# A change to a kernel

A Trainium2 kernel in Tile for eight cores. Each change is traced through the code before it is run; then its result is given, and at the end why.

## The inputs

From the reference program:

~~~python
D_MODEL = 1024
BATCH = 1
SEQ = 256
DEPTH = 1
D_RNN = 1024
RG_BLOCKS = 4
RG_BW = D_RNN // RG_BLOCKS
CONV_W = 4
RG_C = 8.0
N_HEADS = 16
N_KV = 4
HEAD_DIM = 64
HPG = N_HEADS // N_KV
CMP_LEN = 32
CMP_STRIDE = 16
CMP_HID = 256
SEL_LEN = 64
SEL_TOPN = 16
WINDOW = 512
Q_BLK = 64
D_FF = -(-8 * D_MODEL // (3 * 256)) * 256
EPS = 1e-6
FORCE_SCORE = 1e6
Q_W = N_HEADS * HEAD_DIM
KV_W = N_KV * HEAD_DIM
IN_SPLITS = (D_RNN, D_RNN, Q_W, KV_W, KV_W, KV_W, KV_W, KV_W, KV_W, 3 * N_HEADS, 2 * D_MODEL)
D_IN = sum(IN_SPLITS)
kernel_name = "hawk_nsa_parallel_gated_hybrid"
_drawn_inputs = setup_float32
def setup_float32(seed: int = 0) -> dict:
    key = jax.random.key(0)
    ks = jax.random.split(key, 32)
    f32 = jnp.float32
    L = DEPTH
    def nrm(k, shape, fan_in):
        return jax.random.normal(k, shape, f32) * (fan_in ** -0.5)
    a0 = jax.random.uniform(ks[8], (L, D_RNN), f32, 0.9, 0.999)
    return {
        "x": jax.random.normal(ks[0], (BATCH, SEQ, D_MODEL), f32),
        "norm1": 1.0 + 0.02 * jax.random.normal(ks[1], (L, D_MODEL), f32),
        "w_in": nrm(ks[2], (L, D_MODEL, D_IN), D_MODEL),
        "conv_w": nrm(ks[3], (L, CONV_W, D_RNN), CONV_W),
        "conv_b": 0.01 * jax.random.normal(ks[4], (L, D_RNN), f32),
        "rg_wa": nrm(ks[5], (L, RG_BLOCKS, RG_BW, RG_BW), RG_BW),
        "rg_ba": 0.01 * jax.random.normal(ks[6], (L, D_RNN), f32),
        "rg_wi": nrm(ks[7], (L, RG_BLOCKS, RG_BW, RG_BW), RG_BW),
        "rg_bi": 0.01 * jax.random.normal(ks[9], (L, D_RNN), f32),
        "rg_lambda": jnp.log(a0) - jnp.log1p(-a0),
        "q_norm": 1.0 + 0.02 * jax.random.normal(ks[10], (L, HEAD_DIM), f32),
        "k_norm": 1.0 + 0.02 * jax.random.normal(ks[11], (L, 3, HEAD_DIM), f32),
        "cmp_pos_k": 0.02 * jax.random.normal(ks[12], (L, CMP_LEN, HEAD_DIM), f32),
        "cmp_pos_v": 0.02 * jax.random.normal(ks[13], (L, CMP_LEN, HEAD_DIM), f32),
        "cmp_k_w1": nrm(ks[14], (L, CMP_LEN * HEAD_DIM, CMP_HID), CMP_LEN * HEAD_DIM),
        "cmp_k_w2": nrm(ks[15], (L, CMP_HID, HEAD_DIM), CMP_HID),
        "cmp_v_w1": nrm(ks[16], (L, CMP_LEN * HEAD_DIM, CMP_HID), CMP_LEN * HEAD_DIM),
        "cmp_v_w2": nrm(ks[17], (L, CMP_HID, HEAD_DIM), CMP_HID),
        "w_rg_out": nrm(ks[18], (L, D_RNN, D_MODEL), D_RNN),
        "w_nsa_out": nrm(ks[19], (L, Q_W, D_MODEL), Q_W),
        "w_o": nrm(ks[20], (L, D_MODEL, D_MODEL), D_MODEL),
        "norm2": 1.0 + 0.02 * jax.random.normal(ks[21], (L, D_MODEL), f32),
        "w_gate": nrm(ks[22], (L, D_MODEL, D_FF), D_MODEL),
        "w_up": nrm(ks[23], (L, D_MODEL, D_FF), D_MODEL),
        "w_down": nrm(ks[24], (L, D_FF, D_MODEL), D_FF),
    }
def setup_float32(seed=0):
    import zlib
    import numpy as np
    out = dict(_drawn_inputs(seed))
    spreads = {}
    factors = {'norm1': 6.776,
     'conv_b': 7.174,
     'rg_ba': 38.505,
     'rg_bi': 34.521,
     'q_norm': 8.0,
     'k_norm': 8.0,
     'cmp_pos_k': 41.208,
     'cmp_pos_v': 64.0,
     'norm2': 13.037}
    for name, (base, spread) in spreads.items():
        noise = np.random.default_rng([zlib.crc32(name.encode()), seed]).standard_normal(out[name].shape)
        drawn = base * np.exp(spread * noise) if base else spread * noise
        out[name] = __import__('jax').numpy.asarray(drawn.astype(out[name].dtype))
    for name, factor in factors.items():
        out[name] = (out[name] * factor).astype(out[name].dtype)
    return out
def setup_inputs():
    return {k: jnp.asarray(v).astype(jnp.bfloat16) for k, v in setup_float32(0).items()}
~~~

## The kernel

This version passes the check below. Parts that the changes do not touch are left out, as marked.

~~~python
import contextlib
import concourse.bass as bass
from concourse import mybir
from concourse.masks import make_identity
F32 = mybir.dt.float32
BF = mybir.dt.bfloat16
ALU = mybir.AluOpType
ACTF = mybir.ActivationFunctionType
AX = mybir.AxisListType
C8 = ("core_a", "core_b", "hbm")
C4 = ("core_a", "core_b")
GROUPS = [list(range(8))]
def input_shard_spec():
    return {
        "conv_w": (None, None, C4),
        "conv_b": (None, C4),
        "rg_wa": (None, C4, None, "hbm"),
        "rg_wi": (None, C4, None, "hbm"),
        "rg_ba": (None, C8),
        "rg_bi": (None, C8),
        "rg_lambda": (None, C8),
        "w_rg_out": (None, C8, None),
        "w_nsa_out": (None, C8, None),
# ... lines 24 to 27 left out
def kernel(tc, ins, outs):
    nc = tc.nc
    V, S, G, T, SP = nc.vector, nc.scalar, nc.gpsimd, nc.tensor, nc.sync
    x, w_in, out = ins["x"], ins["w_in"][0], outs[0]
    with (
        tc.sbuf_pool(name="cst", bufs=1) as cst,
        tc.sbuf_pool(name="wts", bufs=1) as wts,
        tc.sbuf_pool(name="act", bufs=1) as act,
        tc.sbuf_pool(name="tmp", bufs=2) as tmp,
# ... lines 37 to 39 left out
        tc.psum_pool(name="pc", bufs=1) as pool_c,
        contextlib.ExitStack() as stack,
    ):
        def ps(shape, dt=F32, name="p", tag="a"):
            pool = {"a": pool_a, "s": pool_s, "r": pool_r, "c": pool_c}[tag]
            return pool.tile(shape, dt, name=name, tag=tag)
        order = contextlib.ExitStack()
# ... lines 47 to 53 stand in the diff
        S.dma_start(out=xin[:, 1], in_=x[0, 128:256])
        S.dma_start(out=prow1[:], in_=ins["norm1"][0].rearrange("(k p) -> k p", p=128))
        S.dma_start(out=lamc[:], in_=ins["rg_lambda"][0].rearrange("(p o) -> p o", o=1))
        sp_pid = SP.snap(SP.partition_id())
        sp_grp = SP.snap(sp_pid // 2)
        ident = cst.tile([128, 128], BF, name="ident")
# ... lines 60 to 66 stand in the diff
        V.memset(wz[:], 0.0)
        def preload(func, after, name):
            d = cst.tile([128, 1], F32, name=name)
            S.activation(out=d[:], in_=after, func=func, scale=0.0, bias=1.0)
        def warm(n, tag="r"):
            p = ps([128, 512], name="pwarm", tag=tag)
# ... lines 73 to 87 stand in the diff
        w_nat = wts.tile([128, 8, 304], BF, name="w_nat")
        w_rx = wts.tile([128, 8, 256], BF, name="w_rx")
        w_ry = wts.tile([128, 8, 128], BF, name="w_ry")
# ... lines 91 to 120 stand in the diff
        w_o = wts.tile([128, 8, 1024], BF, name="w_o")
        SP.dma_start(out=w_o[:, 0:4], in_=ins["w_o"][0, 0:512].rearrange("(k p) n -> p k n", p=128))
        SP.dma_start(out=w_o[:, 4:8], in_=ins["w_o"][0, 512:1024].rearrange("(k p) n -> p k n", p=128))
        w_g = wts.tile([128, 8, 352], BF, name="w_g")
        SP.dma_start(out=w_g[:], in_=ins["w_gate"][0].rearrange("(k p) n -> p k n", p=128))
        w_u = wts.tile([128, 8, 352], BF, name="w_u")
        SP.dma_start(out=w_u[:], in_=ins["w_up"][0].rearrange("(k p) n -> p k n", p=128))
        w_d = wts.tile([128, 3, 1024], BF, name="w_d")
        SP.dma_start(out=w_d[:, 0:2, :], in_=ins["w_down"][0, 0:256].rearrange("(k p) n -> p k n", p=128))
        SP.dma_start(out=w_d[0:96, 2, :], in_=ins["w_down"][0, 256:352])
        mhalf = cst.tile([128, 8], F32, name="mhalf")
        V.memset(mhalf[:], -0.5)
        qz = act.tile([128, 4, 256], BF, name="qz")
        V.memset(qz[:], 0.0)
        perm = cst.tile([128, 128], BF, name="perm")
        V.tensor_copy(perm[:, 0:64], ident[:, 64:128])
        V.tensor_copy(perm[:, 64:128], ident[:, 0:64])
        bones = cst.tile([128, 2], BF, name="bones")
        V.memset(bones[:], 0.0)
        V.memset(bones[0:64, 0:1], 1.0)
        V.memset(bones[64:128, 1:2], 1.0)
        mask = cst.tile([128, 128], BF, name="mask")
# ... lines 143 to 149 stand in the diff
        S.activation(out=sq[:], in_=xin[:, 0, :], func=ACTF.Square, accum_out=ssx[:, 0:1])
        pTs = [ps([128, 2, 256], BF, name="pT", tag=t) for t in "sssr"]
        def x_trans(i):
            for k in range(8):
                T.transpose(pTs[k // 2][:, k % 2, i * 128:(i + 1) * 128], xin[:, i, k * 128:(k + 1) * 128], ident[:])
        def pT(k):
            return pTs[k // 2][:, k % 2, :]
# ... lines 157 to 168 stand in the diff
        eqk = act.tile([128, 2], F32, name="eqk")
        V.tensor_scalar(out=eqk[:], in0=ssx[:], scalar1=1e-6, scalar2=None, op0=ALU.mult)
        hT = act.tile([128, 8, 256], BF, name="hT")
        hL = act.tile([128, 8, 256], BF, name="hL")
        def projT(w, name, lo=False, tag="a"):
            p = ps([128, 256], name=name, tag=tag)
            for k in range(8):
                T.matmul(p[:], lhsT=w(k), rhs=hT[:, k, :], start=(k == 0), stop=(k == 7 and not lo))
            if lo:
# ... lines 178 to 205 stand in the diff
        ident2 = cst.tile([128, 32], BF, name="ident2")
        g2h = cst.tile([128, 8], F32, name="g2h")
        cm01 = cst.tile([128, 2, 2, 15], F32, name="cm01")
        cmb = cst.tile([128, 2, 2, 15], F32, name="cmb")
# ... lines 210 to 245 stand in the diff
            pqs = ps([128, 256], name="pqs")
            T.matmul(pqs[:], lhsT=perm[:], rhs=qz[:, 0, :], start=True, stop=False)
            T.matmul(pqs[:], lhsT=perm[:], rhs=qz[:, 3, :], start=False, stop=True)
            V.tensor_copy(qz[64:128, 1, :], pqs[64:128, :])
            S.copy(qz[0:64, 2, :], pqs[0:64, :])
        def q_rms():
            prq = ps([128, 4], name="prq")
            for i in range(2):
                T.matmul(prq[:, 2 * i:2 * i + 2], lhsT=qsq[:, i * 128:(i + 1) * 128], rhs=bones[:], start=True, stop=True)
            for i in range(2):
                V.tensor_scalar(out=rq0[:, 2 * i:2 * i + 2], in0=prq[:, 2 * i:2 * i + 2], scalar1=1.0 / 64,
                                scalar2=eqk[:, i:i + 1], op0=ALU.mult, op1=ALU.add)
        kT = act.tile([128, 256], BF, name="kT")
        vN = act.tile([128, 2, 128], BF, name="vN")
        gth = act.tile([128, 2, 48], F32, name="gth")
        ssk = act.tile([128, 4], F32, name="ssk")
        rk = act.tile([128, 4], F32, name="rk")
        gt = act.tile([128, 2, 3, 2], F32, name="gt")
        pns = []
        def nat(i):
            p = ps([128, 304], name="pnat", tag="s")
            for k in range(8):
                T.matmul(p[:], lhsT=hT[:, k, i * 128:(i + 1) * 128], rhs=w_nat[:, k, :], start=(k == 0), stop=False)
            for k in range(8):
                T.matmul(p[:, 0:128], lhsT=hL[:, k, i * 128:(i + 1) * 128], rhs=w_nat[:, k, 0:128], start=False, stop=(k == 7))
# ... lines 271 to 289 stand in the diff
            pk = ps([128, 256], BF, name="pk", tag="s")
            for i in range(2):
                T.transpose(pk[:, i * 128:(i + 1) * 128], kns[i][:], ident[:])
            V.tensor_scalar(out=kT[:], in0=pk[:], scalar1=gk[:, 0:1], scalar2=None, op0=ALU.mult)
        def gates():
            for i in range(2):
                V.tensor_scalar(out=gt[:, i], in0=gth[:, i, :].rearrange("p (b h) -> p b h", b=3)[:, :, bass.ds(v_pid * 2, 2)],
                                scalar1=0.5, scalar2=0.5, op0=ALU.mult, op1=ALU.add)
# ... lines 298 to 306 left out
        def scores():
            s0 = ps([128, 4, 128], name="s0", tag="s")
            sps.append(s0)
            for c in range(4):
                T.matmul(s0[:, c, :], lhsT=qz[:, c, 0:128], rhs=kT[:, 0:128], start=True, stop=False)
                T.matmul(s0[:, c, :], lhsT=ident[:], rhs=mask[:], start=False, stop=True)
            for h in range(2):
                s = ps([128, 2, 256], name="s1", tag="s")
                sps.append(s)
                for a in range(2):
                    T.matmul(s[:, a, :], lhsT=qz[:, 2 * h + a, 128:256], rhs=kT[:], start=True, stop=False)
                    T.matmul(s[:, a, 128:256], lhsT=ident[:], rhs=mask[:], start=False, stop=True)
        def smax(i, h):
            V.reduce_max(out=mx[:, i, 2 * h:2 * h + (4 if i == 0 else 2)], in_=sps[i + h][:], axis=AX.X)
            for g in ((0, 1) if i == 0 else (h,)):
                V.tensor_scalar(out=nb[:, i, 2 * g:2 * g + 2], in0=mx[:, i, 2 * g:2 * g + 2], scalar1=rq[:, i, g:g + 1],
                                scalar2=-1.0, op0=ALU.mult, op1=ALU.mult)
        def sexp(i, h):
            for a in range(2):
                c = 2 * h + a
                src = sps[0][:, c, :] if i == 0 else sps[1 + h][:, a, :]
                dst = P0[:, c, :] if i == 0 else P1[:, c, :]
                S.activation(out=dst, in_=src, func=ACTF.Exp, scale=rq[:, i, h:h + 1], bias=nb[:, i, c:c + 1],
                             accum_out=sums[:, i, c:c + 1])
# ... lines 331 to 339 left out
        def ptrans(i, h):
            if i == 0:
                pt0 = ps([128, 4, 128], BF, name="pt0", tag="s")
                for c in range(4):
                    T.transpose(pt0[:, c, :], P0[:, c, :], ident[:])
                V.tensor_copy(PT0[:], pt0[:])
            else:
                pt1 = ps([128, 2, 2, 128], BF, name="pt1", tag="s")
                for a in range(2):
                    for b in range(2):
                        T.transpose(pt1[:, a, b, :], P1[:, 2 * h + a, b * 128:(b + 1) * 128], ident[:])
                V.tensor_copy(PT1[:, 2 * h:2 * h + 2], pt1[:])
        xr = act.tile([128, 2, 256], BF, name="xr")
# ... lines 353 to 358 left out
        hs = act.tile([128, 256], F32, name="hs")
        zy = act.tile([128, 256], F32, name="zy")
        y2 = act.tile([128, 256], F32, name="y2")
        ua = act.tile([128, 256], BF, name="ua")
        rxs = []
        def rg_x(hf):
            p = projT(lambda k: w_rx[:, k, hf * 128:(hf + 1) * 128], "prx", tag="r")
            rxs.append(p)
        def rg_zx(hf):
            p = rxs[hf]
            V.tensor_tensor(out=zx[:, hf, 3:259], in0=p[:], in1=Rb[:], op=ALU.mult)
        def rg_conv(hf):
# ... lines 371 to 386 stand in the diff
                                   in1=xr[:, bass.ds(v_half, 1), :].rearrange("p o t -> p (o t)"), op0=ALU.add, op1=ALU.mult)
        def rg_sqrt():
            S.activation(out=m2[:], in_=m2[:], func=ACTF.Sqrt)
            preload(ACTF.Exp, m2[:, 1:2], "dm2")
        def rg_scan():
            V.memset(m2[:, 0:1], 1.0)
            V.tensor_tensor(out=u[:], in0=u[:], in1=m2[:], op=ALU.mult)
            V.tensor_tensor_scan(out=hs[:], data0=av[:], data1=u[:], initial=0.0, op0=ALU.mult, op1=ALU.add)
        SQC = 0.044715 ** 0.5
        GC = 0.7978845608028654
        def rg_y():
            p = projT(lambda k: w_ry[:, k, :], "pry", tag="r")
            V.tensor_tensor(out=zy[:], in0=p[:], in1=Rb[:], op=ALU.mult)
            S.activation(out=y2[:], in_=zy[:], func=ACTF.Square, scale=SQC)
            V.scalar_tensor_tensor(out=y2[:], in0=y2[:], scalar=1.0, in1=zy[:], op0=ALU.add, op1=ALU.mult)
        def rg_y2():
            S.activation(out=y2[:], in_=y2[:], func=ACTF.Tanh, scale=GC)
            V.scalar_tensor_tensor(out=zy[:], in0=y2[:], scalar=1.0, in1=zy[:], op0=ALU.add, op1=ALU.mult)
        def rg_u():
            V.scalar_tensor_tensor(out=ua[:], in0=zy[:], scalar=0.25, in1=hs[:], op0=ALU.mult, op1=ALU.mult)
        def out_proj(w, act_in, dst, tags):
            for n2 in range(4):
                p = ps([128, 2, 256], name="po", tag=tags[n2])
                for n in range(2):
                    T.matmul(p[:, n, :], lhsT=w[:, (2 * n2 + n) * 128:(2 * n2 + n + 1) * 128], rhs=act_in, start=True, stop=True)
                if n2 % 2 == 0:
                    V.tensor_copy(dst[:, 2 * n2:2 * n2 + 2, :], p[:])
                else:
                    S.copy(dst[:, 2 * n2:2 * n2 + 2, :], p[:])
        ya = act.tile([128, 8, 256], BF, name="ya")
# ... lines 417 to 423 stand in the diff
        sc = cb[:, 256:316].rearrange("p (a b c) -> p a b c", a=2, b=2)
        hidx = act.tile([128, 2, 2, 15], F32, name="hidx")
        hid2 = act.tile([128, 2, 2, 15], F32, name="hid2")
# ... lines 427 to 433 left out
        def strided(ap, hf):
            a0 = ap[:, hf:hf + 1]
            return bass.AP(a0.tensor, a0.offset, [list(a0.ap[0]), [2, 16], [16, 15]])
        cps = []
        def cmp_z(m):
            p = projT(lambda k: w_kv[:, k, m:m + 2].rearrange("p a b -> p (a b)"), "pkc")
            cps.append(p)
        def cmp_blk(m):
            for hf in range(2):
                p = cps[(m + hf) % 2]
                r = slice(64 * hf, 64 * hf + 64)
                V.tensor_tensor(out=blk[r, m, :, 0:15], in0=strided(p[r, :], hf), in1=strided(Rb[r, :], hf), op=ALU.mult)
        def cmp_hid(m):
            for c in range(2):
                for j in range(16):
                    T.matmul(hidps[:, m, c, :], lhsT=w_c1[:, m, j, c * 128:(c + 1) * 128], rhs=blk[:, m, j, :],
                             start=(j == 0), stop=(j == 15))
        def cmp_gelu(m):
            hx, h2_ = hidx[:, m], hid2[:, m]
            V.tensor_copy(hx, hidps[:, m, :, 15:16].to_broadcast([128, 2, 15]))
            V.tensor_tensor(out=hx, in0=hidps[:, m, :, 0:15], in1=hx, op=ALU.add)
            S.activation(out=h2_, in_=hx, func=ACTF.Square, scale=SQC)
        def cmp_gelu2(m):
            hx, h2_ = hidx[:, m], hid2[:, m]
            V.scalar_tensor_tensor(out=h2_, in0=h2_, scalar=1.0, in1=hx, op0=ALU.add, op1=ALU.mult)
            S.activation(out=h2_, in_=h2_, func=ACTF.Tanh, scale=GC)
            V.scalar_tensor_tensor(out=hidb[:, m], in0=h2_, scalar=1.0, in1=hx, op0=ALU.add, op1=ALU.mult)
        def cmp_w2(m):
            for c in range(2):
                T.matmul(pc2[0:15, m, :], lhsT=hidb[:, m, c, :], rhs=w_c2[:, m, c, :], start=(c == 0), stop=(c == 1))
            if m == 1:
                V.tensor_scalar(out=vc[0:15, :], in0=pc2[0:15, 1, :], scalar1=0.5, scalar2=None, op0=ALU.mult)
# ... lines 466 to 470 left out
        def cmp_s():
            T.matmul(pkt, lhsT=kcn[0:15, :], rhs=ident[0:15, 0:15], start=True, stop=True)
            V.tensor_scalar(out=kcT[0:64, :], in0=pkt, scalar1=gk[0:64, 1:2], scalar2=None, op0=ALU.mult)
            for i in range(2):
                for h in range(2):
                    T.matmul(sc[:, i, h, :], lhsT=qz[:, 2 * h, i * 128:(i + 1) * 128], rhs=kcT[:], start=True, stop=True)
        def b15(ap):
            return ap.unsqueeze(2).to_broadcast([128, 4, 15])
        def cmp_sm():
            V.tensor_tensor(out=e4[:], in0=sc.rearrange("p a b c -> p (a b) c"), in1=b15(rq[:].rearrange("p a b -> p (a b)")), op=ALU.mult)
            V.tensor_tensor(out=e4[:], in0=e4[:], in1=cmb[:].rearrange("p a b c -> p (a b) c"), op=ALU.add)
            V.reduce_max(out=st4[:], in_=e4[:], axis=AX.X)
            V.tensor_tensor(out=e4[:], in0=e4[:], in1=b15(st4[:]), op=ALU.subtract)
            S.activation(out=e4[:], in_=e4[:], func=ACTF.Exp)
        def cmp_sm2():
            V.tensor_tensor(out=e4[:], in0=e4[:], in1=cm01[:].rearrange("p a b c -> p (a b) c"), op=ALU.mult)
            V.reduce_sum(out=st5[:], in_=e4[:], axis=AX.X)
            V.tensor_scalar(out=st5[:], in0=st5[:], scalar1=1e-30, scalar2=None, op0=ALU.max)
            V.reciprocal(st5[:], st5[:])
            V.tensor_tensor(out=st5[:].rearrange("p (i h) -> p i h", i=2), in0=st5[:].rearrange("p (i h) -> p i h", i=2),
                            in1=gt[:, :, 0, :], op=ALU.mult)
            V.tensor_tensor(out=pcn[:, :, 0:15], in0=e4[:], in1=b15(st5[:]), op=ALU.mult)
        def cmp_pt():
            pct = ps([16, 4, 128], name="pct")
            for c in range(4):
                T.matmul(pct[:, c, :], lhsT=pcn[:, c, :], rhs=ident[:], start=True, stop=True)
            V.tensor_copy(pcT[0:16], pct[:])
        oT = act.tile([128, 256], BF, name="oT")
        ovs = []
        def pv_main():
            po = ps([128, 2, 128], name="pov")
            ovs.append(po)
# ... lines 503 to 512 left out
            V.tensor_copy(oT[:], po[:].rearrange("p a b -> p (a b)"))
# ... lines 514 to 516 left out
        def mg(m):
            p = projT(lambda k: w_mg[:, k, m, :], "pmg")
            V.tensor_tensor(out=mgz[:, m, :], in0=p[:], in1=Rb[:], op=ALU.mult)
            S.activation(out=mgt[:, m, :], in_=mgz[:, m, :], func=ACTF.Tanh, scale=0.5)
# ... lines 521 to 525 left out
        dsts = [ya_r, mg_r, yb_r, h2r, Rn, x1c, *yd_r, *fr]
        cc = stack.enter_context(tc.collective(replica_groups=GROUPS, shared_outs=[d[:] for d in dsts], sems=len(dsts)))
        def xchg(dst, src, **pat):
# ... lines 529 to 562 stand in the diff
        G.memset(pcn[:], 0.0)
        G.memset(cm01[:], 1.0)
        for i in range(2):
            for h in range(2):
                G.affine_select(out=cm01[:, i, h, :], in_=cm01[:, i, h, :], compare_op=ALU.is_ge, fill=0.0,
                                base=128 * i - 31, pattern=[[-16, 15]], channel_multiplier=1)
        G.tensor_scalar(out=cmb[:], in0=cm01[:], scalar1=-1.0, scalar2=1e30, op0=ALU.add, op1=ALU.mult)
        G.tensor_scalar(out=ident2[:], in0=ident[:, 0:32], scalar1=2.0, scalar2=None, op0=ALU.mult)
        smax(0, 0)
        order.close()
        sexp(0, 0)
# ... lines 574 to 623 stand in the diff
        T.transpose(ppg[:], prow2[:], ident[0:8, 0:8])
        V.tensor_scalar(out=g2h[:], in0=ppg[:], scalar1=0.5, scalar2=None, op0=ALU.mult)
        order.enter_context(tc.manual_schedule(engines={mybir.EngineType.PE}))
        def sum8(src, tag):
            p = ps([128, 256], name="psum8", tag=tag)
            for r in range(8):
                T.matmul(p[:], lhsT=ident[:], rhs=src[:, r].rearrange("p a b -> p (a b)"), start=(r == 0), stop=(r == 7))
            return p
        preload(ACTF.Sqrt, yb[:, 7, 255:256], "dm3")
        t1 = act.tile([128, 8, 32], F32, name="t1")
        t2 = act.tile([128, 8, 32], F32, name="t2")
        tT = act.tile([128, 8, 32], BF, name="tT")
        p = sum8(ya_r, "a")
# ... lines 637 to 651 stand in the diff
        x1q = act.tile([128, 8, 32], BF, name="x1q")
        S.activation(out=x1q[:], in_=px1[:], func=ACTF.Square, scale=0.5)
        pn2 = ps([128, 32], name="pn2", tag="a")
        for k in range(8):
            T.matmul(pn2[:], lhsT=ones[:], rhs=x1q[:, k, :], start=(k == 0), stop=(k == 7))
        warm(8)
        r2 = act.tile([128, 2, 32], F32, name="r2")
        V.tensor_scalar(out=r2[:, 0, :], in0=pn2[:], scalar1=1.0 / 1024, scalar2=1e-6, op0=ALU.mult, op1=ALU.add)
        S.activation(out=r2[:, 0, :], in_=r2[:, 0, :], func=ACTF.Sqrt)
        preload(ACTF.Silu, r2[:, 0, 0:1], "dm4")
# ... lines 662 to 664 left out
        V.tensor_scalar(out=x1b[:], in0=px1[:], scalar1=0.5, scalar2=None, op0=ALU.mult)
        xchg(x1c, x1b[:], rearrange="R p S t -> S p R t")
        ff = act.tile([128, 3, 256], BF, name="ff")
        Rf = Rn[:].rearrange("p a b -> p (a b)")
        for f in range(3):
            m = 128 if f < 2 else 96
            pg = ps([128, 256], name="pgt", tag="a")
            pu = ps([128, 256], name="put", tag="r")
            for w, pp in ((w_g, pg), (w_u, pu)):
                for k in range(8):
                    T.matmul(pp[0:m, :], lhsT=w[:, k, f * 128:f * 128 + m], rhs=h2r[:, k].rearrange("p a b -> p (a b)"),
                             start=(k == 0), stop=(k == 7))
            sg = tmp.tile([128, 256], F32, name="sg")
# ... lines 678 to 700 stand in the diff
                     start=True, stop=False)
            for r in range(8):
                T.matmul(pf[:], lhsT=ident[:], rhs=yd_r[i][:, r, :], start=False, stop=(r == 7))
            V.tensor_copy(fo[i][:], pf[:])
            xchg(fr[i], fo[i][:], repeat="R p c -> S p R c")
            (SP if i == 0 else S).dma_start(out=out[0, i * 128:(i + 1) * 128, :], in_=fr[i][:].rearrange("p a b -> p (a b)"))
        order.close()
~~~

## The check

Each version is built for the chip and then run in the instruction-level simulator with its race detector on. The run must end, and the outputs must be finite and agree with the reference within bounds. A version can fail by a data race, a semaphore race, a deadlock, NaN or inf, wrong values, a read of memory that it has not written, or a refusal by the build. The simulator fills memory that was never written with NaN and refuses most reads of bytes that still belong to an earlier tile. Tile gives a tile its slot at its first write; tiles of one tag take their slots in the order in which the code first writes them, while other ready work may be reordered; a deadlock over slots is found when the kernel is built.

## Change 1, to the kernel above

~~~diff
--- before.py
+++ after.py
@@ -47,7 +47,8 @@
         order.enter_context(tc.manual_schedule())
         xin = act.tile([128, 2, 1024], BF, name="xin")
         prow1 = cst.tile([8, 128], BF, name="prow1")
-        prow = cst.tile([64, 128], BF, name="prow")
+        prowA = cst.tile([12, 128], BF, name="prowA")
+        prowB = cst.tile([36, 128], BF, name="prowB")
         prow2 = cst.tile([8, 128], BF, name="prow2")
         lamc = cst.tile([128, 1], BF, name="lamc")
         SP.dma_start(out=xin[:, 0], in_=x[0, 0:128])
@@ -60,7 +61,7 @@
         make_identity(nc, ident[:])
         one1 = cst.tile([128, 2], F32, name="one1")
         V.memset(one1[:], 1.0)
-        V.memset(prow[:], 0.0)
+        V.memset(prowB[:], 0.0)
         ones = cst.tile([128, 128], BF, name="ones")
         V.memset(ones[:], 1.0)
         wz = cst.tile([128, 512], BF, name="wz")
@@ -73,15 +74,12 @@
             for _ in range(n):
                 T.matmul(p[:], lhsT=ones[:], rhs=wz[:], start=True, stop=True)
         preload(ACTF.Softplus, one1[:, 0:1], "dm0")
-        for dst, src in ((prow[29:30, 0:64], ins["q_norm"][:, :]), (prow[29:30, 64:128], ins["q_norm"][:, :]),
-                         (prow[30:31, :], ins["k_norm"][0, 1:3].rearrange("(o a) d -> o (a d)", o=1)),
-                         (prow[31:32, 0:64], ins["k_norm"][:, 0]),
-                         (prow[32:48, :], ins["cmp_pos_k"][0].rearrange("(j l) d -> j (l d)", l=2)),
-                         (prow[48:64, :], ins["cmp_pos_v"][0].rearrange("(j l) d -> j (l d)", l=2)),
-                         (prow[16:24, :], ins["conv_w"][0].rearrange("w (h p) -> (w h) p", p=128)),
-                         (prow[24:26, :], ins["conv_b"][0].rearrange("(h p) -> h p", p=128)),
-                         (prow[26:27, :], ins["rg_ba"][:, :]), (prow[27:28, :], ins["rg_bi"][:, :]),
-                         (prow2[:], ins["norm2"][0].rearrange("(k p) -> k p", p=128))):
+        for dst, src in ((prowA[0:8, :], ins["conv_w"][0].rearrange("w (h p) -> (w h) p", p=128)),
+                         (prowA[8:10, :], ins["conv_b"][0].rearrange("(h p) -> h p", p=128)),
+                         (prowA[10:11, :], ins["rg_ba"][:, :]), (prowA[11:12, :], ins["rg_bi"][:, :]),
+                         (prowB[0:1, 0:64], ins["q_norm"][:, :]), (prowB[0:1, 64:128], ins["q_norm"][:, :]),
+                         (prowB[1:2, :], ins["k_norm"][0, 1:3].rearrange("(o a) d -> o (a d)", o=1)),
+                         (prowB[2:3, 0:64], ins["k_norm"][:, 0])):
             G.dma_start(out=dst, in_=src)
         wi = w_in.rearrange("(k p) n -> p k n", p=128)
         w_q = wts.tile([128, 8, 128], BF, name="w_q")
@@ -91,30 +89,30 @@
         w_kv = wts.tile([128, 8, 3, 64], BF, name="w_kv")
         w_mg = wts.tile([128, 8, 2, 128], BF, name="w_mg")
         KV0 = 3072
+        w_c1 = wts.tile([128, 2, 16, 256], BF, name="w_c1")
+        w_c2 = wts.tile([128, 2, 2, 64], BF, name="w_c2")
+        w_a = wts.tile([128, 2, 2, 128], BF, name="w_a")
+        w_ro = wts.tile([128, 1024], BF, name="w_ro")
+        w_no = wts.tile([128, 1024], BF, name="w_no")
         SP.dma_start(out=w_q[:], in_=wi[:, :, bass.ds(sp_pid * 128 + 2048, 128)])
+        SP.dma_start(out=w_rx[:], in_=wi[:, :, bass.ds(sp_grp * 256, 256)])
+        SP.dma_start(out=w_a[:, 0], in_=ins["rg_wa"][0, 0].rearrange("(k p) n -> p k n", p=128))
+        SP.dma_start(out=w_a[:, 1], in_=ins["rg_wi"][0, 0].rearrange("(k p) n -> p k n", p=128))
         for dst, src in ((0, 2), (1, 4), (2, 3), (3, 5)):
             SP.dma_start(out=w_nat[:, :, dst * 64:(dst + 1) * 64],
                          in_=wi[:, :, bass.ds(sp_grp * 64 + (KV0 + src * 256), 64)])
         SP.dma_start(out=w_nat[:, :, 256:304], in_=wi[:, :, 4608:4656])
         for m in range(2):
             SP.dma_start(out=w_kv[:, :, m, :], in_=wi[:, :, bass.ds(sp_grp * 64 + (KV0 + m * 256), 64)])
-        w_c1 = wts.tile([128, 2, 16, 256], BF, name="w_c1")
-        w_c2 = wts.tile([128, 2, 2, 64], BF, name="w_c2")
-        w_a = wts.tile([128, 2, 2, 128], BF, name="w_a")
         SP.dma_start(out=w_c1[:, 0], in_=ins["cmp_k_w1"][0].rearrange("(j p) h -> p j h", p=128))
         SP.dma_start(out=w_c2[:, 0], in_=ins["cmp_k_w2"][0].rearrange("(j p) h -> p j h", p=128))
-        SP.dma_start(out=w_rx[:], in_=wi[:, :, bass.ds(sp_grp * 256, 256)])
-        SP.dma_start(out=w_a[:, 0], in_=ins["rg_wa"][0, 0].rearrange("(k p) n -> p k n", p=128))
-        SP.dma_start(out=w_a[:, 1], in_=ins["rg_wi"][0, 0].rearrange("(k p) n -> p k n", p=128))
+        SP.dma_start(out=w_ry[:], in_=wi[:, :, bass.ds(sp_pid * 128 + 1024, 128)])
         SP.dma_start(out=w_c1[:, 1], in_=ins["cmp_v_w1"][0].rearrange("(j p) h -> p j h", p=128))
         SP.dma_start(out=w_c2[:, 1], in_=ins["cmp_v_w2"][0].rearrange("(j p) h -> p j h", p=128))
-        SP.dma_start(out=w_ry[:], in_=wi[:, :, bass.ds(sp_pid * 128 + 1024, 128)])
-        w_ro = wts.tile([128, 1024], BF, name="w_ro")
         SP.dma_start(out=w_ro[:], in_=ins["w_rg_out"][0])
+        SP.dma_start(out=w_no[:], in_=ins["w_nsa_out"][0])
         for m in range(2):
             SP.dma_start(out=w_mg[:, :, m, :], in_=wi[:, :, bass.ds(sp_pid * 128 + (4656 + 1024 * m), 128)])
-        w_no = wts.tile([128, 1024], BF, name="w_no")
-        SP.dma_start(out=w_no[:], in_=ins["w_nsa_out"][0])
         xown = act.tile([128, 1024], BF, name="xown")
         V.memset(xown[:], 0.0)
         SP.dma_start(out=xown[0:32, :], in_=x[0, bass.ds(sp_pid * 32, 32), :])
@@ -143,7 +141,10 @@
         V.memset(mask[:], 0.0)
         v_pid = V.snap(V.partition_id())
         v_half = V.snap(v_pid % 2)
-        warm(6)
+        zx = act.tile([128, 2, 260], BF, name="zx")
+        V.memset(zx[:, :, 0:3], 0.0)
+        cb = ps([128, 512], name="cb", tag="c")
+        warm(4)
         par1 = cst.tile([128, 8], F32, name="par1")
         ssx = act.tile([128, 2], F32, name="ssx")
         sq = tmp.tile([128, 1024], BF, name="sq")
@@ -157,12 +158,11 @@
         x_trans(0)
         pps1 = ps([128, 8], BF, name="pps1")
         T.transpose(pps1[:], prow1[:], ident[0:8, 0:8])
-        V.tensor_copy(par1[:], pps1[:])
         x_trans(1)
-        warm(2)
         sq = tmp.tile([128, 1024], BF, name="sq")
         V.tensor_tensor_reduce(out=sq[:], in0=xin[:, 1, :], in1=xin[:, 1, :], scale=1.0, scalar=0.0,
                                op0=ALU.mult, op1=ALU.add, accum_out=ssx[:, 1:2])
+        V.tensor_copy(par1[:], pps1[:])
         V.tensor_scalar(out=ssx[:], in0=ssx[:], scalar1=1.0 / 1024, scalar2=1e-6, op0=ALU.mult, op1=ALU.add)
         rsx = act.tile([128, 2], F32, name="rsx")
         G.tensor_tensor(out=rsx[:], in0=ssx[:], in1=mhalf[:, 0:2], op=ALU.pow)
@@ -178,28 +178,21 @@
                 for k in range(8):
                     T.matmul(p[:], lhsT=w(k), rhs=hL[:, k, :], start=False, stop=(k == 7))
             return p
-        for k in range(8):
-            S.activation(out=hT[:, k, :], in_=pT(k), func=ACTF.Copy, scale=par1[:, k:k + 1])
-        for k in range(8):
-            V.scalar_tensor_tensor(out=hL[:, k, :], in0=pT(k), scalar=par1[:, k:k + 1], in1=hT[:, k, :],
-                                   op0=ALU.mult, op1=ALU.subtract)
         sp = cst.tile([128, 1], F32, name="sp")
         S.activation(out=sp[:], in_=lamc[:], func=ACTF.Softplus, scale=-1.0)
+        pq = ps([128, 256], name="pq")
+        for a in range(4):
+            S.activation(out=hT[:, a, :], in_=pT(a), func=ACTF.Copy, scale=par1[:, a:a + 1])
+            V.tensor_scalar(out=hT[:, a + 4, :], in0=pT(a + 4), scalar1=par1[:, a + 4:a + 5], scalar2=None, op0=ALU.mult)
+            for k in (a, a + 4):
+                T.matmul(pq[:], lhsT=w_q[:, k, :], rhs=hT[:, k, :], start=(k == 0), stop=False)
         preload(ACTF.Exp, sp[:], "dm1")
-        pq = ps([128, 256], name="pq")
-        pw = ps([128, 256], name="pw")
-        for k in range(10):
-            if k < 8:
-                T.matmul(pq[:], lhsT=w_q[:, k, :], rhs=hT[:, k, :], start=(k == 0), stop=False)
-            if k >= 2:
-                T.matmul(pq[:], lhsT=w_q[:, k - 2, :], rhs=hL[:, k - 2, :], start=False, stop=(k == 9))
-            if k < 8:
-                T.matmul(pw[:], lhsT=ones[:], rhs=wz[:, 0:256], start=True, stop=True)
         sp4 = cst.tile([128, 2], F32, name="sp4")
         hrs = act.tile([128, 2], F32, name="hrs")
         dg = act.tile([128, 2, 2, 128], BF, name="dg")
         Rb = act.tile([128, 256], F32, name="Rb")
-        par = cst.tile([128, 64], F32, name="par")
+        parA = cst.tile([128, 12], F32, name="parA")
+        parB = cst.tile([128, 36], F32, name="parB")
         gk = cst.tile([128, 2], F32, name="gk")
         hb = cst.tile([128, 2], F32, name="hb")
         cdiag = cst.tile([128, 8, 128], BF, name="cdiag")
@@ -210,36 +203,36 @@
         kcT = act.tile([128, 15], BF, name="kcT")
         vc = act.tile([128, 64], BF, name="vc")
         pcT = act.tile([128, 4, 128], BF, name="pcT")
-        zx = act.tile([128, 2, 260], BF, name="zx")
         pcn = act.tile([128, 4, 16], BF, name="pcn")
         blk = act.tile([128, 2, 16, 16], BF, name="blk")
         G.affine_select(out=mask[:], in_=mask[:], compare_op=ALU.is_ge, fill=-1e30, base=0,
                         pattern=[[-1, 128]], channel_multiplier=1)
-        def params_pe():
-            pps = ps([128, 64], BF, name="pps", tag="r")
-            T.transpose(pps[:], prow[:], ident[0:64, 0:64])
-            S.copy(par[:], pps[:])
-        def params():
+        pA, pB, pR = cb[:, 208:220], cb[:, 220:256], cb[:, 256:512]
+        def params_a():
+            T.matmul(pA, lhsT=prowA[:], rhs=ident[0:12, 0:12], start=True, stop=True)
+            V.tensor_copy(parA[:], pA)
             V.tensor_scalar(out=sp4[:, 0:1], in0=sp[:], scalar1=4.0, scalar2=None, op0=ALU.mult)
             V.tensor_scalar(out=sp4[:, 1:2], in0=sp[:], scalar1=-4.0, scalar2=None, op0=ALU.mult)
-            V.tensor_scalar(out=gk[:, 0:1], in0=par[:, 29:30], scalar1=par[:, 30:31], scalar2=0.125, op0=ALU.mult, op1=ALU.mult)
-            V.tensor_scalar(out=gk[:, 1:2], in0=par[:, 29:30], scalar1=par[:, 31:32], scalar2=0.125, op0=ALU.mult, op1=ALU.mult)
-            V.tensor_scalar(out=hb[:], in0=par[:, 26:28], scalar1=0.5, scalar2=None, op0=ALU.mult)
+            V.tensor_scalar(out=hb[:], in0=parA[:, 10:12], scalar1=0.5, scalar2=None, op0=ALU.mult)
+        def params_b():
+            T.matmul(pB, lhsT=prowB[:], rhs=ident[0:36, 0:36], start=True, stop=True)
+            V.tensor_copy(parB[:], pB)
+            V.tensor_scalar(out=gk[:, 0:1], in0=parB[:, 0:1], scalar1=parB[:, 1:2], scalar2=0.125, op0=ALU.mult, op1=ALU.mult)
+            V.tensor_scalar(out=gk[:, 1:2], in0=parB[:, 0:1], scalar1=parB[:, 2:3], scalar2=0.125, op0=ALU.mult, op1=ALU.mult)
         def diag_r():
             for i in range(2):
-                V.tensor_scalar(out=dg[:, 0, i, :], in0=ident[:], scalar1=rsx[:, i:i + 1], scalar2=None, op0=ALU.mult)
-                V.scalar_tensor_tensor(out=dg[:, 1, i, :], in0=ident[:], scalar=rsx[:, i:i + 1], in1=dg[:, 0, i, :],
+                G.tensor_scalar(out=dg[:, 0, i, :], in0=ident[:], scalar1=rsx[:, i:i + 1], scalar2=None, op0=ALU.mult)
+            for i in range(2):
+                G.scalar_tensor_tensor(out=dg[:, 1, i, :], in0=ident[:], scalar=rsx[:, i:i + 1], in1=dg[:, 0, i, :],
                                        op0=ALU.mult, op1=ALU.subtract)
         def bcast_r():
-            pR = ps([128, 256], name="pR", tag="r")
             for l in range(2):
-                T.matmul(pR[:], lhsT=ones[:], rhs=dg[:, l].rearrange("p a b -> p (a b)"), start=(l == 0), stop=(l == 1))
-            S.copy(Rb[:], pR[:])
+                T.matmul(pR, lhsT=ones[:], rhs=dg[:, l].rearrange("p a b -> p (a b)"), start=(l == 0), stop=(l == 1))
+            S.copy(Rb[:], pR)
         qsq = act.tile([128, 256], BF, name="qsq")
         def q_ev():
             V.tensor_copy(qz[0:64, 0, :], pq[0:64, :])
             V.tensor_copy(qz[64:128, 3, :], pq[64:128, :])
-            S.activation(out=qsq[:], in_=pq[:], func=ACTF.Square)
         rq = act.tile([128, 2, 2], F32, name="rq")
         rq0 = act.tile([128, 4], F32, name="rq0")
         def q_swap():
@@ -271,19 +264,24 @@
             pns.append(p)
         def nat_ev(i):
             p = pns[i]
+            kk = tmp.tile([128, 128], F32, name="kk")
+            V.tensor_copy(kk[:], p[:, 0:128])
             for a in range(2):
                 sk = tmp.tile([128, 64], BF, name="sk")
-                S.activation(out=sk[:], in_=p[:, a * 64:(a + 1) * 64], func=ACTF.Square,
-                             accum_out=ssk[:, 2 * i + a:2 * i + a + 1])
-            S.activation(out=gth[:, i, :], in_=p[:, 256:304], func=ACTF.Tanh, scale=hrs[:, i:i + 1])
+                V.tensor_tensor_reduce(out=sk[:], in0=kk[:, a * 64:(a + 1) * 64], in1=kk[:, a * 64:(a + 1) * 64], scale=1.0, scalar=0.0,
+                                       op0=ALU.mult, op1=ALU.add, accum_out=ssk[:, 2 * i + a:2 * i + a + 1])
+            kks.append(kk)
             V.tensor_scalar(out=ssk[:, 2 * i:2 * i + 2], in0=ssk[:, 2 * i:2 * i + 2], scalar1=1.0 / 64,
                             scalar2=eqk[:, i:i + 1], op0=ALU.mult, op1=ALU.add)
             V.tensor_scalar(out=vN[:, i, :], in0=p[:, 128:256], scalar1=rsx[:, i:i + 1], scalar2=None, op0=ALU.mult)
+        def nat_g(i):
+            S.activation(out=gth[:, i, :], in_=pns[i][:, 256:304], func=ACTF.Tanh, scale=hrs[:, i:i + 1])
+        kks = []
         kns = []
         def k_norm(i):
             kn = tmp.tile([128, 128], BF, name="kn")
             for a in range(2):
-                V.tensor_scalar(out=kn[:, a * 64:(a + 1) * 64], in0=pns[i][:, a * 64:(a + 1) * 64],
+                V.tensor_scalar(out=kn[:, a * 64:(a + 1) * 64], in0=kks[i][:, a * 64:(a + 1) * 64],
                                 scalar1=rk[:, 2 * i + a:2 * i + a + 1], scalar2=None, op0=ALU.mult)
             kns.append(kn)
         def k_trans():
@@ -371,16 +369,18 @@
             pc = ps([128, 256], name="pc", tag="r")
             for j in range(4):
                 T.matmul(pc[:], lhsT=cdiag[:, 2 * j + hf, :], rhs=zx[:, hf, j:j + 256], start=(j == 0), stop=(j == 3))
-            V.tensor_scalar(out=xr[:, hf, :], in0=pc[:], scalar1=par[:, 24 + hf:25 + hf], scalar2=None, op0=ALU.add)
+            V.tensor_scalar(out=xr[:, hf, :], in0=pc[:], scalar1=parA[:, 8 + hf:9 + hf], scalar2=None, op0=ALU.add)
         def rg_gate(m):
             p = ps([128, 256], name="pg", tag="r")
             for k in range(2):
                 T.matmul(p[:], lhsT=w_a[:, m, k, :], rhs=xr[:, k, :], start=(k == 0), stop=(k == 1))
             S.activation(out=thg[:, m, :], in_=p[:], func=ACTF.Tanh, scale=0.5, bias=hb[:, m:m + 1])
-        def rg_a():
+        def rg_a1():
             S.activation(out=av[:], in_=thg[:, 0, :], func=ACTF.Exp, scale=sp4[:, 1:2], bias=sp4[:, 1:2])
             S.activation(out=tl[:], in_=thg[:, 0, :], func=ACTF.Tanh, scale=sp4[:, 0:1], bias=sp4[:, 0:1])
+        def rg_a2():
             V.tensor_tensor(out=a2[:], in0=av[:], in1=av[:], op=ALU.mult)
+        def rg_a3():
             V.scalar_tensor_tensor(out=m2[:], in0=a2[:], scalar=1.0, in1=tl[:], op0=ALU.add, op1=ALU.mult)
         def rg_ui():
             V.scalar_tensor_tensor(out=u[:], in0=thg[:, 1, :], scalar=1.0,
@@ -417,7 +417,6 @@
         ya_r = act.tile([128, 8, 8, 32], BF, name="ya_r")
         yb = act.tile([128, 8, 256], BF, name="yb")
         yb_r = act.tile([128, 8, 8, 32], BF, name="yb_r")
-        cb = ps([128, 512], name="cb", tag="c")
         hidps = cb[:, 0:64].rearrange("p (m c n) -> p m c n", m=2, c=2)
         pc2 = cb[:, 64:192].rearrange("p (m d) -> p m d", m=2)
         pkt = cb[0:64, 192:207]
@@ -529,34 +528,58 @@
             sem = cc.sems[[d is dst for d in dsts].index(True)]
             inc = cc.remote_dma_broadcast_einops(dst[:], src, remote_sem=sem, **pat)
             cc.wait_inc(sem, inc, acquire=[dst[:]])
+        rg_x(0)
+        params_a()
+        rg_x(1)
+        diag_r()
+        bcast_r()
+        for r in (0, 2, 4, 6, 1, 3, 5, 7):
+            S.activation(out=cdiag[:, r, :], in_=ident[:], func=ACTF.Copy, scale=parA[:, r:r + 1])
+        for dst, src in ((prowB[4:20, :], ins["cmp_pos_k"][0].rearrange("(j l) d -> j (l d)", l=2)),
+                         (prowB[20:36, :], ins["cmp_pos_v"][0].rearrange("(j l) d -> j (l d)", l=2)),
+                         (prow2[:], ins["norm2"][0].rearrange("(k p) -> k p", p=128))):
+            G.dma_start(out=dst, in_=src)
+        for k in range(8):
+            if k == 7:
+                rg_zx(0)
+                rg_zx(1)
+                rg_conv(0)
+                rg_conv(1)
+            V.scalar_tensor_tensor(out=hL[:, k, :], in0=pT(k), scalar=par1[:, k:k + 1], in1=hT[:, k, :],
+                                   op0=ALU.mult, op1=ALU.subtract)
+            T.matmul(pq[:], lhsT=w_q[:, k, :], rhs=hL[:, k, :], start=False, stop=(k == 7))
+        S.activation(out=qsq[:], in_=pq[:], func=ACTF.Square)
+        rg_gate(0)
+        rg_gate(1)
+        rg_a1()
+        q_ev()
         nat(0)
-        q_ev()
+        V.tensor_scalar(out=hrs[:], in0=rsx[:], scalar1=0.5, scalar2=None, op0=ALU.mult)
+        rg_ui()
         q_swap()
         q_rms()
-        V.tensor_scalar(out=hrs[:], in0=rsx[:], scalar1=0.5, scalar2=None, op0=ALU.mult)
+        rg_a2()
+        nat_ev(0)
+        rg_a3()
         nat(1)
-        nat_ev(0)
-        diag_r()
         G.tensor_copy(w_kv[:, :, 2, :], w_kv[:, :, 0, :])
-        G.tensor_tensor(out=rq[:].rearrange("p a b -> p (a b)"), in0=rq0[:], in1=mhalf[:, 0:4], op=ALU.pow)
         G.tensor_tensor(out=rk[:, 0:2], in0=ssk[:, 0:2], in1=mhalf[:, 0:2], op=ALU.pow)
+        rg_sqrt()
         nat_ev(1)
         G.tensor_tensor(out=rk[:, 2:4], in0=ssk[:, 2:4], in1=mhalf[:, 0:2], op=ALU.pow)
-        params_pe()
-        bcast_r()
+        G.tensor_tensor(out=rq[:].rearrange("p a b -> p (a b)"), in0=rq0[:], in1=mhalf[:, 0:4], op=ALU.pow)
+        nat_g(0)
+        nat_g(1)
+        params_b()
+        cmp_z(0)
         k_norm(0)
-        cmp_z(0)
-        params()
         k_norm(1)
         cmp_z(1)
-        G.memset(zx[:], 0.0)
         for m in range(2):
-            G.tensor_copy(blk[:, m, :, 15], par[:, 32 + 16 * m:48 + 16 * m])
+            G.tensor_copy(blk[:, m, :, 15], parB[:, 4 + 16 * m:20 + 16 * m])
         k_trans()
         cmp_blk(0)
         scores()
-        for r in (0, 2, 4, 6, 1, 3, 5, 7):
-            S.activation(out=cdiag[:, r, :], in_=ident[:], func=ACTF.Copy, scale=par[:, 16 + r:17 + r])
         G.memset(kcT[:], 0.0)
         G.memset(vc[:], 0.0)
         G.memset(pcT[:], 0.0)
@@ -574,50 +597,39 @@
         cmp_hid(0)
         smax(1, 0)
         sexp(0, 1)
+        cmp_gelu(0)
+        cmp_gelu2(0)
         smax(1, 1)
-        cmp_blk(1)
-        cmp_gelu(0)
-        rg_x(0)
+        rg_scan()
         sexp(1, 0)
-        rg_zx(0)
-        cmp_gelu2(0)
-        rg_x(1)
         cmp_w2(0)
         cmp_kn()
-        rg_zx(1)
-        rg_conv(0)
-        rg_conv(1)
+        cmp_blk(1)
         sexp(1, 1)
         gates()
+        cmp_s()
+        cmp_sm()
+        cmp_sm2()
+        rg_y()
+        rg_y2()
+        rg_u()
         pscale(0, 0)
         ptrans(0, 0)
-        cmp_s()
-        rg_gate(0)
-        rg_gate(1)
-        cmp_sm()
         pscale(1, 0)
         ptrans(1, 0)
-        rg_a()
-        cmp_sm2()
         pscale(1, 1)
         ptrans(1, 1)
-        rg_ui()
-        rg_sqrt()
         cmp_hid(1)
         cmp_gelu(1)
+        cmp_gelu2(1)
+        cmp_w2(1)
         cmp_pt()
-        rg_y()
-        rg_scan()
-        cmp_gelu2(1)
-        rg_y2()
-        cmp_w2(1)
-        rg_u()
         out_proj(w_ro, ua[:], ya, "rara")
         xchg(ya_r, ya[:].rearrange("p n (s t) -> p n s t", s=8), rearrange="R p n S t -> S p R n t")
         pv_main()
+        out_proj(w_no, oT[:], yb, "rsrs")
         mg(0)
         mg(1)
-        out_proj(w_no, oT[:], yb, "rsrs")
         xchg(mg_r, mgt[:].rearrange("p m (s t) -> p m s t", s=8), rearrange="R p m S t -> S p R m t")
         xchg(yb_r, yb[:].rearrange("p n (s t) -> p n s t", s=8), rearrange="R p n S t -> S p R n t")
         ppg = ps([128, 8], BF, name="ppg")
@@ -637,15 +649,17 @@
         V.scalar_tensor_tensor(out=t1[:], in0=mg_r[:, :, 0, :], scalar=1.0, in1=p[:].rearrange("p (a b) -> p a b", a=8),
                                op0=ALU.add, op1=ALU.mult)
         px1 = ps([128, 8, 32], name="px1", tag="s")
-        warm(8)
+        warm(5)
         p = sum8(yb_r, "a")
         V.scalar_tensor_tensor(out=t2[:], in0=mg_r[:, :, 1, :], scalar=1.0, in1=p[:].rearrange("p (a b) -> p a b", a=8),
                                op0=ALU.add, op1=ALU.mult)
         V.tensor_tensor(out=tT[:], in0=t1[:], in1=t2[:], op=ALU.add)
+        warm(3)
         for n in range(8):
             T.matmul(px1[:, n, :], lhsT=xown[:, n * 128:(n + 1) * 128], rhs=ident2[:], start=True, stop=False)
             for k in range(8):
                 T.matmul(px1[:, n, :], lhsT=w_o[:, k, n * 128:(n + 1) * 128], rhs=tT[:, k, :], start=False, stop=(k == 7))
+        warm(4)
         h2 = act.tile([128, 8, 32], BF, name="h2")
         V.tensor_tensor(out=h2[:], in0=px1[:], in1=g2h[:].unsqueeze(2).to_broadcast([128, 8, 32]), op=ALU.mult)
         xchg(h2r, h2[:], repeat="R p k t -> S p k R t")
@@ -678,23 +692,25 @@
             su = tmp.tile([128, 256], F32, name="su")
             V.tensor_tensor(out=sg[0:m, :], in0=pg[0:m, :], in1=Rf[0:m, :], op=ALU.mult)
             S.activation(out=sg[0:m, :], in_=sg[0:m, :], func=ACTF.Silu)
-            V.tensor_tensor(out=su[0:m, :], in0=pu[0:m, :], in1=Rf[0:m, :], op=ALU.mult)
-            V.tensor_tensor(out=ff[0:m, f, :], in0=sg[0:m, :], in1=su[0:m, :], op=ALU.mult)
+            V.tensor_tensor(out=su[0:m, :], in0=sg[0:m, :], in1=Rf[0:m, :], op=ALU.mult)
+            V.tensor_tensor(out=ff[0:m, f, :], in0=su[0:m, :], in1=pu[0:m, :], op=ALU.mult)
         yd = [act.tile([128, 1024], BF, name=f"yd{i}") for i in range(2)]
         fo = [act.tile([128, 128], BF, name=f"fo{i}") for i in range(2)]
+        pdn = [[ps([128, 512], name="pdn", tag=t) for t in tt] for tt in ("ss", "sc")]
+        def down(i, n, fs):
+            for f in fs:
+                m = 128 if f < 2 else 96
+                T.matmul(pdn[i][n][:], lhsT=ff[0:m, f, i * 128:(i + 1) * 128], rhs=w_d[0:m, f, n * 512:(n + 1) * 512],
+                         start=(f == 0), stop=(f == 2))
+        down(0, 0, (0, 1))
+        down(0, 1, (0, 1))
         for i in range(2):
-            for n in range(2):
-                p = ps([128, 512], name="pdn", tag="s")
-                for f in range(3):
-                    m = 128 if f < 2 else 96
-                    T.matmul(p[:], lhsT=ff[0:m, f, i * 128:(i + 1) * 128], rhs=w_d[0:m, f, n * 512:(n + 1) * 512],
-                             start=(f == 0), stop=(f == 2))
-                if n == 0:
-                    V.tensor_copy(yd[i][:, 0:512], p[:])
-                else:
-                    S.copy(yd[i][:, 512:1024], p[:])
+            down(i, 0, (2,) if i == 0 else (0, 1, 2))
+            down(i, 1, (2,) if i == 0 else (0, 1, 2))
+            V.tensor_copy(yd[i][:, 0:512], pdn[i][0][:])
+            S.copy(yd[i][:, 512:1024], pdn[i][1][:])
             xchg(yd_r[i], yd[i][:].rearrange("p (s c) -> p s c", s=8), rearrange="R p S c -> S p R c")
-        warm(6)
+        warm(3)
         for i in range(2):
             pf = ps([128, 128], name="pf", tag="a")
             T.matmul(pf[:], lhsT=x1c[:].rearrange("p a b -> p (a b)")[:, i * 128:(i + 1) * 128], rhs=ident[:],
~~~

### Trace

1. Hunks in order.
 - `prow` splits into `prowA` [12,128] and `prowB` [36,128]; the memset moves to `prowB`; parameter DMAs are re-indexed, with the `cmp_pos_*` and `norm2` loads moved later.
 - SP weight loads are reordered; the tiles are unchanged.
 - `zx` and `cb` (tag c) are created earlier; `warm(6)` becomes `warm(4)`; `warm(2)` (tag r) goes; the `par1` copy moves.
 - `hT` is split over S and V, interleaved with `pq`; `pw` goes; the `hL` loop moves to the main sequence.
 - `params_a`, `params_b` and `bcast_r` now use columns of `cb`; `diag_r` moves to G.
 - `nat_ev` copies K to `kk` and sums squares on V; `nat_g` is new; `rg_a` is split in three.
 - The main sequence is rewritten: `rg_x`, `params_a`, `diag_r` and `bcast_r` come first, and `rg_zx` and `rg_conv` sit inside the `hL` loop.
 - The tail changes warm counts, the `su` product, and `down` with `pdn` on tags s,s,s,c.

2. Parameter rows. `prowA` gets rows 0:8 (`conv_w`), 8:10 (`conv_b`), 10 (`rg_ba`) and 11 (`rg_bi`): all 12 rows written, each 128 wide. Readers use `parA[:, 8 + hf]`, `parA[:, 10:12]` and `parA[:, r]` for r in 0..7, with r = 2j+hf from `(w h)`. The indices agree. `prowB` is zeroed, then gets row 0 (two halves), row 1, row 2 columns 0:64, and rows 4:36. Readers use columns 0, 1, 2, 4:20 and 20:36. Rows 0:64 of `gk[:, 1:2]` use the k_norm[0] half. No unwritten byte is read.

3. `cb` columns. The existing users are 0:64, 64:192, 192:207 and 256:316. New: pA 208:220, pB 220:256, pR 256:512. pR overlaps `sc` (256:316), but `S.copy(Rb[:], pR)` reads it long before `cmp_s` writes, and Tile tracks the tensor. Does a `start=True` clear another open group? PE runs each group through to its stop before the next `cb` group in the printed order, so no partial sum is open when the bits are cleared. This closes.

4. How many banks can tag r have? The Trainium skill's PSUM page gives eight 2 KiB banks per partition, and a PSUM tile is padded to a bank. The pool lines are left out, but the passing code bounds them. `pTs = [... for t in "sssr"]` has all four tiles written in `x_trans(0)` before any reader, so s has at least 3. The old `pq` and `pw`, both tag a, were live together: `pw` was written at k=0 while `pq` was still accumulating to k=9. So a has at least 2. `pc` has `bufs=1`. Hence r has at most 8-3-2-1 = 2.

5. Tiles of tag r in first-write order in the new code: `pwarm` from `warm(4)`, then `pTs[3]` (chunks k=6 and 7), then `prx` from `rg_x(0)`, then `prx` from `rg_x(1)`, then the `rg_conv` tiles. `pwarm` has no reader after its matmuls, so with two slots `rg_x(0)` takes its slot. `pTs[3]` holds the other.

6. When does `pTs[3]` free? Its readers are `hT` for k=6,7 and `hL` for k=6,7: `V.scalar_tensor_tensor(out=hL[:, k, :], in0=pT(k), ...)`. The last is k=7. In the old code all eight `hL` ops came before any new r tile after `pTs[3]`.

7. Run the new loop. k=0: V computes `hL[0]` from `pT(0)` with no r wait. k=3: the same, from `pTs[1]`. k=6: V reads `pTs[3]`. k=7: before the `hL[7]` line come `rg_zx(0)`, `rg_zx(1)`, `rg_conv(0)` and `rg_conv(1)`. So in V's written order, `hL[7]` follows `rg_zx(0)`, `rg_zx(1)` and both bias adds in `rg_conv`.

8. Question: where does `rg_x(1)` get its slot? Either `pTs[3]` frees, which needs `hL[7]`, or `prx` 0 frees, which needs its reader `rg_zx(0)`: `V.tensor_tensor(out=zx[:, hf, 3:259], in0=p[:], in1=Rb[:], ...)`. That reads `Rb`, written by `S.copy(Rb[:], pR)`, which needs the `bcast_r` matmuls. PE's order is `rg_x(0)`, the `params_a` matmul, `rg_x(1)`, `bcast_r`. So `rg_x(1)` waits for `rg_zx(0)`, which waits for `Rb`, which waits for PE to get past `rg_x(1)`. The other route, `hL[7]`, stands behind `rg_zx(0)` and also behind `rg_zx(1)`, which reads `rg_x(1)` itself. Both routes close into a cycle.

9. Could reordering break it? `hL[7]` has its data: `pT(7)`, `par1` and `hT[7]` are all ready, so a free scheduler could lift it ahead of `rg_zx(0)`. But this region lies under `order.enter_context(tc.manual_schedule())`, with no engine list, and `order.close()` comes only after `smax(0, 0)`. The later use names `engines={mybir.EngineType.PE}`, so the bare form reads as keeping every engine in written order. V then stays in order, and so does PE.

10. Remaining places, briefly. s slots: `nat(0)` comes after `hL` 0..5 releases the three s tiles. The `pnat` tiles, `pk` and `scores` follow with releases by `nat_ev`, `nat_g` and the kT copy written before the scores. For `pdn`, three s tiles plus c come after `px1` and the `cb` uses. G's new operands `ident`, `rsx` and `dg` are in SBUF, so the no-PSUM rule for GpSimd is kept. `kk` and `kn` in `tmp` have two buffers for two trips. In the tail, `su = sg*Rf` then `su*pu` is the same product as before. `zx[:, :, 0:3]` is zeroed, 3:259 is written by `rg_zx`, and the conv reads at most column 258.

11. Weighing. The operands, indices and arithmetic of the other hunks hold. The one fault is the slot cycle on tag r, built from two slots at most, `pTs[3]` held to `hL[7]`, and `rg_x(1)` ahead of `bcast_r`. It does not depend on timing; it turns only on the manual order meaning written order. The forecast is that the build finds the slot deadlock.

Verdict before the run: it deadlocks (chance of passing: 10 in 100).

### Result

The version was refused by the build.

~~~text
ValueError: I-379: Engine Pool is invalid for TensorScalarPtr instruction. Must be DVE. A scalar_tensor_tensor runs only on the Vector engine (DVE), and the compiler refuses the program. Use nc.vector.scalar_tensor_tensor
~~~

## Trying a fix

The message refuses a scalar_tensor_tensor on Pool: instruction I-379, TensorScalarPtr must be DVE. Change 1 set this off by turning both `diag_r` lines from `V` to `G`; the `G.scalar_tensor_tensor` line is the only Pool call of that name printed. A repair can put the residual on Vector; the `G.tensor_scalar` line may stay, as the message names the other call. Behind it stands step 8's cycle: `rg_x(1)` wants a third tag r slot while `pTs[3]` waits for `hL[7]` and the first `prx` for `Rb`, whose matmuls follow `rg_x(1)` on PE. Tag a has at least two slots; `pps1` is read by the `par1` copy, so only `pq` is live. Giving `rg_x(1)` tag a breaks the cycle and keeps the new order.

~~~diff
--- before.py
+++ after.py
@@ -224,5 +224,5 @@
                 G.tensor_scalar(out=dg[:, 0, i, :], in0=ident[:], scalar1=rsx[:, i:i + 1], scalar2=None, op0=ALU.mult)
             for i in range(2):
-                G.scalar_tensor_tensor(out=dg[:, 1, i, :], in0=ident[:], scalar=rsx[:, i:i + 1], in1=dg[:, 0, i, :],
+                V.scalar_tensor_tensor(out=dg[:, 1, i, :], in0=ident[:], scalar=rsx[:, i:i + 1], in1=dg[:, 0, i, :],
                                        op0=ALU.mult, op1=ALU.subtract)
         def bcast_r():
@@ -361,5 +361,5 @@
         rxs = []
         def rg_x(hf):
-            p = projT(lambda k: w_rx[:, k, hf * 128:(hf + 1) * 128], "prx", tag="r")
+            p = projT(lambda k: w_rx[:, k, hf * 128:(hf + 1) * 128], "prx", tag="ra"[hf])
             rxs.append(p)
         def rg_zx(hf):
~~~

Vector accepts the residual, and Tile orders it after Pool's `dg[:, 0]`. `rg_x(1)` takes the slot of `pps1`; `rg_zx(0)` and `rg_zx(1)` free both `prx` tiles before `rg_conv` and `pqs` need slots, so two slots per tag suffice. The risks left are a Pool refusal of `tensor_scalar` with a pointer scalar, and the left-out pool counts. Both look smaller than the chance that the rest holds. Chance of passing: 77 in 100.

The patched version passed the check.

The run confirms that Pool accepts `G.tensor_scalar` with a per-partition scalar and that the residual builds on `V`; the patched version was not run on a chip. The patch cures the refusal, giving up Pool for half of `diag_r`. The move of `rg_x(1)` to tag a was not tested alone, so "Behind it stands step 8's cycle" is unproven; its slot count for tag r rests on left-out pool lines. The words "two slots per tag suffice" can be meant only of tags r and a: tag s needs at least three, as step 4 counts.

## Why change 1 failed

The rule that decides the case comes from the message: an engine must have the very instruction that is issued on it, and `scalar_tensor_tensor` runs only on the Vector engine. Before the change both lines of the `diag_r` loop were `V.` calls, which kept that instruction on the one engine allowed to run it.

On a chip. The build refuses this version, so no program exists and nothing reaches a chip.

The trace in hindsight. Step 10 passed over the fault. It says "G's new operands `ident`, `rsx` and `dg` are in SBUF, so the no-PSUM rule for GpSimd is kept". That tests where the operands live and assumes that the instruction itself may run on Pool. Step 1 had already noted "`diag_r` moves to G"; asking of each moved call whether Pool has that instruction would have separated the two. In the printed kernel `G.tensor_scalar` stands in the `cmb` line, while the other printed `scalar_tensor_tensor` calls are `V.` calls.

Steps 4 to 9 found a slot cycle on tag r, which the runs neither confirm nor deny: the refused version names only the instruction, and the patched version changes the tag of `rg_x(1)` along with the engine. Step 11 called the cycle "The one fault", which the message shows to be false, and step 9 rests on reading the bare `manual_schedule()` as binding every engine.

Step 6 also erred about the old code: its `warm(2)`, which step 1 lists as tag r, stands after `x_trans(1)` and so wrote a new r tile after `pTs[3]` and ahead of the `hL` loop. That does not change the order traced for the new code.

To carry over. When a call moves to another engine, check that this engine accepts that very instruction, besides checking where its operands live. A `scalar_tensor_tensor` moved from Vector to Pool is refused by the build, while a `tensor_scalar` with a per-partition scalar stays there in the patched version.
